# A change to a kernel

A Trainium2 kernel in raw Bass. Each change is traced through the code before it is run; then its result is given, and at the end why.

## The inputs

From the reference program:

~~~python
D_MODEL = 1024
BATCH = 1
SEQ = 512
DEPTH = 1
CONV_W = D_MODEL // 2
N_HEADS = 8
HEAD_DIM = (D_MODEL - CONV_W) // N_HEADS
ATTN_W = N_HEADS * HEAD_DIM
IN_COLS = 3 * CONV_W + 3 * ATTN_W
CONV_K = 3
D_FF = 2816
PLE_DIM = 256
DILATED_PAIRS = ((128, 1), (512, 4), (2048, 16))
BLOCK = 128
EPS = 1e-6
MIX_WIDTH = D_MODEL
A_HEADS = 4
A_DV = MIX_WIDTH // 2 // A_HEADS
A_DK = A_DV // 2
B_HEADS = 4
B_DV = MIX_WIDTH // 2 // B_HEADS
B_DK = B_DV // 2
A_QK = A_HEADS * A_DK
A_V = A_HEADS * A_DV
B_QK = B_HEADS * B_DK
B_V = B_HEADS * B_DV
GLA_RANK = 16
GLA_GATE_TEMP = 16.0
CONV_W_2 = 3
CHUNK = 64
IN_WIDTHS = (2 * A_QK, A_V, A_V, 4 * A_HEADS, B_QK, B_QK, B_V, B_V, 2 * GLA_RANK)
IN_COLS_2 = 2 * A_QK + A_V + A_V + 4 * A_HEADS + B_QK + B_QK + B_V + B_V + 2 * GLA_RANK
_drawn_inputs = setup_inputs
def setup_inputs(seed=0):
    out = dict(first_inputs(seed))
    for name, value in second_inputs(seed + 1).items():
        if name != "x":
            out[name + "_2"] = value
    return out
def setup_inputs(seed=0):
    import zlib
    import numpy as np
    out = dict(_drawn_inputs(seed))
    spreads = {}
    factors = {'conv_b': 7.12,
     'ffn_conv_b': 8.0,
     'g_ple': 6.096,
     'mlstm_conv_b_2': 4.954,
     'mlstm_norm_2': 3.201,
     'gla_b_2': 34.865,
     'ffn_conv_b_2': 6.084,
     'gla_norm_2': 5.644}
    for name, (base, spread) in spreads.items():
        noise = np.random.default_rng([zlib.crc32(name.encode()), seed]).standard_normal(out[name].shape)
        drawn = base * np.exp(spread * noise) if base else spread * noise
        out[name] = __import__('jax').numpy.asarray(drawn.astype(out[name].dtype))
    for name, factor in factors.items():
        out[name] = (out[name] * factor).astype(out[name].dtype)
    return out
~~~

## The kernel

This version passes the check below. Parts that the changes do not touch are left out, as marked.

~~~python
from contextlib import ExitStack
import concourse.bass as bass
from concourse import mybir
F32 = mybir.dt.float32
F32R = mybir.dt.float32r
ALU = mybir.AluOpType
ACT = mybir.ActivationFunctionType
P = 128
T = 512
NT = T // P
D = 1024
DK = D // P
# ... lines 13 to 17 left out
HD = 64
H2 = 4
DV = 128
UW = 8 * P
NS = 6
# ... lines 23 to 37 left out
NPRM = _param_columns()
class Stage:
    def __init__(self, sem, base):
        self.sem = sem
        self.base = base
UNITS = {}
# ... lines 44 to 49 left out
        UNITS[name] = (at, n)
# ... lines 51 to 56 left out
def tokens(j, n=1):
    return slice(j * P, (j + n) * P)
def build(nc, dram, out):
    ctx = ExitStack()
    with ctx:
        base = [(nc.sbuf_base + 63) // 64 * 64]
        def put(name, shape, dt, at=None):
            size = 4
            for s in shape[1:]:
                size *= s
            if at is None:
                at = base[0]
                base[0] += (size + 31) // 32 * 32
            return nc.alloc_sbuf_tensor_at(name, shape, dt, offset=at)
        KB = 1024
        X = put("X", [P, DK, T], F32)
# ... lines 73 to 75 left out
        A_at = base[0]
# ... lines 77 to 79 left out
        RAW = put("RAW", [P, NS, UW], F32)
        WL = put("WL", [P, NS, UW], F32R, WL_at)
        WH = put("WH", [P, NS, UW], F32R)
        TMP_at = base[0]
        TMP = put("TMP", [P, 4, T], F32)
        PAD = put("PAD", [P, 2, T + 2], F32)
        ACC = put("ACC", [P, T], F32)
        SQ = put("SQ", [P, 2, T], F32)
        RS = put("RS", [P, T], F32)
# ... lines 89 to 94 stand in the diff
        YL = put("YL", [P, DK, T], F32R, S_at + 16 * KB)
        YC = put("YC", [P, CK, T], F32, S_at + 8 * KB)
        QT = put("QT", [P, CK, T], F32, S_at + 32 * KB)
        KT = put("KT", [P, CK, T], F32, S_at + 40 * KB)
        V = put("V", [P, NT, CW], F32, S_at + 48 * KB)
        BT = put("BT", [P, H1, T], F32, S_at + 56 * KB)
        YA = put("YA", [P, NT, CW], F32, S_at + 72 * KB)
        SC = put("SC", [P, 2, T], F32, S_at + 80 * KB)
        PT = put("PT", [P, 2, T], F32, S_at + 84 * KB)
# ... lines 104 to 111 left out
        GH = put("GH", [P, DK, T], F32R, S_at)
        GL = put("GL", [P, DK, T], F32R, S_at + 16 * KB)
        R = S_at + 32 * KB
        VB = put("VB", [P, NT, CW], F32, R)
        YB = put("YB", [P, H2, T], F32, R + 8 * KB)
        AO = put("AO", [P, NT, CW], F32, R + 16 * KB)
        KQT = put("KQT", [P, 2, 2, T], F32, R + 24 * KB)
        XG = put("XG", [P, 2, T], F32, R + 32 * KB)
        SAB = put("SAB", [P, 2, 2, T], F32, R + 32 * KB)
        LVB = put("LVB", [P, 2, 2, T], F32, R + 40 * KB)
        STB = put("STB", [P, 2, T], F32, R + 44 * KB)
        LM = put("LM", [P, 7 * HD], F32, R + 48 * KB)
        AK = put("AK", [P, 2, T], F32, R + 52 * KB)
# ... lines 125 to 135 stand in the diff
        PS = ctx.enter_context(nc.psum_tensor("PS", [P, 8, T], F32))
        pb = [PS[:, i, :] for i in range(8)]
        def sem(name):
            return ctx.enter_context(nc.semaphore(name))
        def prm(name, i=0, rows=slice(0, P)):
            return PRM[rows, PCOLS[name] + i:PCOLS[name] + i + 1]
# ... lines 142 to 146 left out
        def ge(eng, s, v, more=0):
            if isinstance(s, Stage):
                s, more = s.sem, more + s.base
            eng.wait_ge(s, v + more)
        def wait(eng, s, i, per, v):
            if per * i + v > 0:
                ge(eng, s, per * i + v)
# ... lines 154 to 165 stand in the diff
        s_hi = sem("s_hi")
        s_split = sem("s_split")
        s_used = sem("s_used")
        s_xin = [sem(f"s_xin{i}") for i in range(4)]
# ... lines 170 to 193 left out
        for w in ("pad", "t1", "ta", "t3", "act", "up", "h", "sh", "sl"):
            s_chunk = sem(f"s_ffn_{w}")
            FS["ffn"][w], FS["ffn2"][w] = Stage(s_chunk, 0), Stage(s_chunk, FC)
        s_pin, s_ph, s_pl, s_pgt, s_sg, s_pm, s_ppj, s_pp = (
# ... lines 198 to 203 stand in the diff
        s_ybr = sem("s_ybr")
        s_y2p = sem("s_y2p")
        STAB = (TMP[:, 2:4, :], STB)
# ... lines 207 to 211 left out
        (s_sel, s_row, s_rw8, s_gabs, s_stk, s_stt, s_cols, s_dup, s_msk, s_gpr, s_lax, s_la, s_xg, s_lm) = (
            sem(f"s_{w}") for w in ("sel", "row", "rw8", "gabs", "stk", "stt", "cols", "dup", "msk", "gpr", "lax",
                                      "la", "xg", "lm"))
        s_vb, s_aof, s_dd, s_ee, s_lv, s_gs, s_gb, s_sad, s_sao, s_go, s_oc, s_ybq = (
            sem(f"s_{w}") for w in ("vb", "aof", "dd", "ee", "lv", "gs", "gb", "sad", "sao", "go", "oc", "ybq"))
        s_apad, s_a1, s_a3, s_aqk, s_br, s_va, s_zero = (
            sem(f"s_{w}") for w in ("apad", "a1", "a3", "aqk", "br", "va", "zero"))
        s_bc, s_ms2, s_ad, s_w, s_sw, s_mo, s_hb, s_hf, s_hst, s_gn, s_y2t, s_y2h, s_y2l = (
# ... lines 220 to 229 left out
        def _(sp):
            def load_x(k):
                sp.dma_start(X[:, k:k + 2, :], dram["x"][:, k:k + 2, :]).then_inc(s_xin[k // 2], 16)
            load_x(0)
            sp.dma_start(PRM[:], dram["params"]).then_inc(s_prm, 16)
            for u in range(NU):
                slot, width = u % NS, width_of(u)
                if u >= NS:
                    sp.wait_ge(s_used, u - NS + 1)
                sp.dma_start(RAW[:, slot, 0:width], dram["w"][u, :, 0:width]).then_inc(s_raw[slot], 16)
                if u < 3:
                    load_x(2 * u + 2)
                if u == 0:
                    sp.dma_start(CST[:], dram["consts"]).then_inc(s_cst, 16)
                if u == 3:
                    sp.dma_start(BT[:], dram["bias"]).then_inc(s_bt, 16)
# ... lines 246 to 250 left out
        def _(pool):
            def split(u):
                slot, width = u % NS, width_of(u)
                if u >= NS:
                    pool.wait_ge(s_used, u - NS + 1)
                pool.wait_ge(s_raw[slot], 16 * (u // NS + 1))
                nc.gpsimd.tensor_scalar(WH[:, slot, 0:width], RAW[:, slot, 0:width], 1.0, 1.0, ALU.mult, ALU.mult
                                        ).then_inc(s_hi, 1)
                pool.wait_ge(s_hi, u + 1)
                nc.gpsimd.tensor_tensor(WL[:, slot, 0:width], RAW[:, slot, 0:width],
                                        WH[:, slot, 0:width].bitcast(F32), ALU.subtract).then_inc(s_split, 1)
# ... lines 262 to 299 stand in the diff
                                        ALU.subtract).then_inc(s_y2p, 1)
            split_range(UNITS["wo2"][0] + NS, UNITS["ffn2"][0] + NS)
            def over_rms(n, mix, done, tiles):
# ... lines 303 to 310 left out
        def _(pe):
# ... lines 312 to 315 left out
            def ready(u):
                pe.wait_ge(s_split, u + 1)
# ... lines 318 to 326 left out
            def col_unit(u, o, hi, lo, each=None):
                return col_tiles(u, range(DK), range(DK), o, hi, lo, each)
# ... lines 329 to 438 left out
            nc.tensor.matmul(pb[0], INVD, ACC[:], start=True, stop=True).then_inc(s_ycms, 1)
# ... lines 440 to 450 left out
            for m in range(WB, DK):
                ready(UNITS["wo"][0] + m)
                ge(pe, s_x["ffn"], m - WB + 1)
                col_unit(UNITS["wo"][0] + m, pb[m % WB], YH, YL).then_inc(s_used, 1)
            def ffn(f, norm, down, free):
                S, u0 = FS[f], UNITS[f][0]
                def chunk(c):
                    for w, s in enumerate((S["pad"], S["up"])):
# ... lines 459 to 461 left out
                        col_unit(u, pb[2 * (c % FB) + w], AH, AL).then_inc(s_used, 1)
# ... lines 463 to 499 left out
            for m in range(DK):
                u = UNITS["pgate"][0] + m
                ready(u)
# ... lines 503 to 506 left out
                col_unit(u, pb[m % 2], AH, AL, s_gl["ple"] if m == 0 else None).then_inc(s_used, 1)
            def key_query_units(pair, bank):
                for n in range(2):
# ... lines 510 to 519 stand in the diff
                u = UNITS["bva"][0] + n
                ready(u)
                row_unit(u, n, GH, GL, each=s_gl["mix2"]).then_inc(s_used, 1)
            u = UNITS["small"][0]
            ready(u)
            pe.wait_ge(s_pgt, DK)
            col_unit(u, pb[0], GH, GL, s_gl["mix2"]).then_inc(s_used, 1)
            statistic("mix2", True, bank=2)
            for n in range(2, 4):
                u = UNITS["bvb"][0] + n - 2
                ready(u)
                row_unit(u, n, GH, GL).then_inc(s_used, 1)
                if n == 2:
                    pe.wait_ge(s_row, 1)
# ... lines 534 to 563 stand in the diff
                    kq = level(3 + m) if m < 6 else KQT[:, p, :, :]
                    for u in range(2):
                        c = slice(j * P + u * HD, j * P + (u + 1) * HD)
# ... lines 567 to 571 left out
                if n:
                    pe.wait_ge(s_sao, n)
                for l, c in ((2, tokens(j)), (1, tokens(j ^ 1)), (0, slice(2 * P, T) if j < 2 else slice(0, 2 * P))):
                    kq = level(l)
                    for hh in range(2):
                        r = slice(hh * HD, (hh + 1) * HD)
                        ins = nc.tensor.matmul(PS[:, 2 + hh, c], kq[r, 0, tokens(j)], kq[r, 1, c],
                                               start=True, stop=True)
                ins.then_inc(s_gb, 1)
            def mix_step(n):
                p, j = divmod(n, NT)
# ... lines 583 to 591 stand in the diff
                        ins = nc.tensor.matmul(PS[:, 6 + hh, tokens(i)], SAB[:, n % 2, hh, tokens(i)],
# ... lines 593 to 621 stand in the diff
            def stabilisers(h):
                if h == 0:
                    pe.wait_ge(s_zero, 32)
# ... lines 625 to 631 left out
            def lstm_scores(n):
                h, j = divmod(n, NT)
                hp, ht = (h % 2) * HD, h // 2
                if n == 0:
                    pe.wait_ge(s_aqk, 4)
                    pe.wait_ge(s_sao, 2 * NT)
                if n >= 2:
                    pe.wait_ge(s_sw, 2 * (n - 1))
                nc.tensor.matmul(pb[2 + n % 2], AK[hp:hp + HD, ht, tokens(j)], AQ[hp:hp + HD, ht, :],
                                 start=True, stop=True).then_inc(s_ms2, 1)
# ... lines 642 to 648 stand in the diff
                    pe.wait_ge(s_sw, 2 * n + d + 1)
                    tiles = range(j, NT) if d == 0 else range(0, j + 1)
                    for i in tiles:
                        m = NT * d + i
                        first = j == (0 if d == 0 else i) and m % 3 == 0
                        ins = nc.tensor.matmul(state_bank(d, i), WT[:, n % 2, d, tokens(i)], VA[:, j, h, :],
                                               start=first, stop=(j == NT - 1), skip_group_check=True)
                ins.then_inc(s_mo, 1)
            def output_gate(n):
                m, third = divmod(n, 3)
                u = UNITS["br"][0] + m
                if third == 0:
                    ready(u)
# ... lines 662 to 668 stand in the diff
                    ins.then_inc(s_used, 1)
            def turn_output(n):
                if n < H2:
# ... lines 672 to 676 left out
                src = YB[:, n, :] if n < H2 else YM[:, n - H2, :]
# ... lines 678 to 720 left out
            for m in range(WB, DK):
                ready(u0 + m)
                pe.wait_ge(s_mix, m - WB + 1)
                col_unit(u0 + m, pb[m % WB], YH, YL).then_inc(s_used, 1)
# ... lines 725 to 729 left out
        def _(act):
            n_ac = [0]
            def link(ins):
                n_ac[0] += 1
                ins.then_inc(s_ac, 1)
                act.wait_ge(s_ac, n_ac[0])
            A = nc.scalar.activation
            def norm_tile(n, gain, i, per, j, hi, x=None, split=True):
                src = at(X, i, j, per) if x is None else x
# ... lines 739 to 756 left out
            def head_root(u):
                act.wait_ge(s_hms, u + 1)
                q = u < CK
                A(SC[:, u % 2, :], pb[2 + u % 2], ACT.Sqrt, bias=EPS64_C if q else EPS_C,
                  scale=1.0 if q else 1.0 / HD).then_inc(s_hsd, 1)
# ... lines 762 to 797 left out
            for n in range(steps + 1):
# ... lines 799 to 803 left out
                if n >= 1:
# ... lines 805 to 809 left out
                    A(PT[:, m % 2, 0:w], pb[4 + m % 2][:, 0:w], ACT.Copy).then_inc(s_ptc, 1)
# ... lines 811 to 820 left out
            A(TMP[:, 3, :], pb[0], ACT.Sqrt, bias=EPS_C, scale=float(D) / CW).then_inc(s_ycsd, 1)
            for j in range(CK):
                act.wait_ge(s_yn, j + 1)
                A(YH[:, j, :], SC[:, j % 2, :], ACT.Copy).then_inc(s_ynh, 1)
            act.wait_ge(s_yt, 1)
            act.wait_ge(s_yl, CK)
            for b in range(CK):
                A(YH[:, CK + b, :], pb[4 + b], ACT.Copy, scale=prm("g_oa", b)).then_inc(s_yh, 1)
# ... lines 829 to 832 left out
            def ffn(f, norm, func, down):
                S = FS[f]
                norm_root(norm)
                def chunk(i, j):
                    wait(act, S["pad"], i, 2, j + 1)
                    wait(act, S["h"], i, 2, j - 1)
                    A(TMP[:, j, :], PAD[:, j, 0:T], ACT.Identity, bias=prm_at("fcb" + sfx, 0, i, 2, j),
                      scale=prm_at("fcw" + sfx, 0, i, 2, j)).then_inc(S["t1"].sem, 1)
                    wait(act, S["t3"], i, 2, j + 1)
                    A(TMP[:, j, :], TMP[:, j, :], func).then_inc(S["act"].sem, 1)
                    wait(act, S["h"], i, 2, j + 1)
                    A(at(SH, i, j, 2), TMP[:, 2 + j, :], ACT.Copy).then_inc(S["sh"].sem, 1)
# ... lines 845 to 848 left out
                if f == "ffn":
                    ge(act, S["sl"], FC)
                    act.dma_start(PIN[:], dram["p"]).then_inc(s_pin, 16)
                    act.wait_ge(s_pin, 16)
                    for q in range(2):
                        A(PH[:, q, :], PIN[:, q, :], ACT.Copy).then_inc(s_ph, 1)
# ... lines 855 to 865 left out
            for m in range(DK):
# ... lines 867 to 870 left out
                A(PP[:, m, :], pb[PBANK[m % 4]], ACT.Copy).then_inc(s_pp, 1)
                if m == 3:
                    norm_root("ple")
                    act.dma_start(SAB[64:96, 1, 1, :], dram["gla_w"]).then_inc(s_sel, 16)
            for m in range(DK + 2):
                if m < DK:
                    act.wait_ge(s_pgt, m + 1)
                    A(SG[:, m, :], TMP[:, m % 2, :], ACT.Sigmoid).then_inc(s_sg, 1)
                if m >= 2:
# ... lines 880 to 885 stand in the diff
            link(A(ROW[1], SQ[32:40, 0, :], ACT.Identity, bias=prm("gfb", 0, slice(32, 40))))
            link(A(ROW[2], ROW[1], ACT.Abs))
            link(A(ROW[2], ROW[2], ACT.Exp, scale=-1.0))
# ... lines 889 to 921 stand in the diff
                d = DIST[p][l % 2].rearrange("p d (n s w) -> p d n s w", s=2, w=b)
                A(d[:, :, :, 0, :], d[:, :, :, 0, :], ACT.Exp, scale=-1.0 / 16.0)
                A(d[:, :, :, 1, :], d[:, :, :, 1, :], ACT.Exp, scale=1.0 / 16.0).then_inc(s_ee, 1)
            def conv_first_tap(m):
                dst = (AQ if m < 2 else AK)[:, m % 2, :]
                act.wait_ge(s_apad, m + 1)
                A(dst, PAD[:, 0, 0:T], ACT.Identity, bias=prm("mcb", m), scale=prm("mcw", m)).then_inc(s_a1, 1)
# ... lines 929 to 932 left out
            def heads_out(p):
                act.wait_ge(s_go, NT * (p + 1))
                act.wait_ge(s_lv, NL * (p + 1))
                A(YB[:, 2 * p:2 * p + 2, :], PS[:, 6:8, :], ACT.Copy).then_inc(s_oc, 1)
            def far_copied(n):
                act.wait_ge(s_gb, n + 1)
                if n >= 2:
                    act.wait_ge(s_go, n - 1)
# ... lines 941 to 960 stand in the diff
                for m in taps.get(l, ()):
# ... lines 962 to 980 stand in the diff
                    A(YH[:, H2 + m, :], BR[:, m, :], ACT.Copy).then_inc(s_y2h, 1)
            def high_turned(heads):
                for m in heads:
                    act.wait_ge(s_y2t, H2 + m + 1)
                    A(YH[:, m, :], pb[TBANK[H2 + m]], ACT.Copy, scale=prm("mnorm", m)).then_inc(s_y2h, 1)
            def stabilisers_copied(h):
                act.wait_ge(s_bc, h + 1)
                act.wait_ge(s_ybq, 1)
# ... lines 989 to 991 left out
                for d in range(2):
                    A(STAB[h % 2][:, d, :], pb[d], ACT.Copy).then_inc(s_bcc, 1)
# ... lines 994 to 1000 left out
            for n in range(NT * H2 + 1):
                if n < NT * H2:
# ... lines 1003 to 1005 left out
                    for d in range(2):
# ... lines 1007 to 1011 left out
                        A(WT[:, n % 2, d, tokens(j)], WT[:, n % 2, d, tokens(j)], ACT.Exp).then_inc(s_w, 1)
# ... lines 1013 to 1025 left out
                if n == 3 * H2 + 1:
# ... lines 1027 to 1029 left out
                    act.wait_ge(s_ybq, 2)
                    A(MSS[:, 0:3 * NT], MSS[:, 0:3 * NT], ACT.Sqrt, bias=EPS_C, scale=1.0 / DV).then_inc(s_gn, 1)
# ... lines 1032 to 1037 left out
            act.wait_ge(s_ybq, 3)
            A(MSS[:, 3 * NT:], MSS[:, 3 * NT:], ACT.Sqrt, bias=EPS_C, scale=1.0 / DV).then_inc(s_gn, 1)
            high_turned(range(3, 4))
            for m in range(DK):
                act.wait_ge(s_used, UNITS["wo2"][0] + m + 1)
                norm_tile("post", None, m // 2, 2, m % 2, None, x=pb[m % WB], split=False)
                A(MIX[:, m, :], pb[m % WB], ACT.Copy, scale=prm("post2", m)).then_inc(s_mix, 1)
# ... lines 1045 to 1049 left out
        def _(dve):
            V_ = nc.vector
            n_vc = [0]
            def link(ins):
                n_vc[0] += 1
                ins.then_inc(s_vc, 1)
                dve.wait_ge(s_vc, n_vc[0])
            def low(n, gain, i, per, j, hi, lo):
# ... lines 1058 to 1180 left out
            def ffn(f, norm, down):
# ... lines 1182 to 1184 left out
                def up(i, j):
                    wait(dve, s_used, i, 4, u0 + 2 * j + 2)
                    wait(dve, S["sl"], i, 2, j - 1)
                    V_.tensor_tensor(TMP[:, 2 + j, :], pb[2 * ((2 * i + j) % FB) + 1], RS[:], ALU.mult).then_inc(S["up"].sem, 1)
                def chunk(i, j):
# ... lines 1190 to 1197 left out
                    V_.scalar_tensor_tensor(t, PAD[:, j, 1:T + 1], prm_at("fcw" + sfx, FC, i, 2, j), t,
                                            ALU.mult, ALU.add).then_inc(S["ta"].sem, 1)
                    wait(dve, S["ta"], i, 2, j + 1)
                    V_.scalar_tensor_tensor(t, PAD[:, j, 2:T + 2], prm_at("fcw" + sfx, 2 * FC, i, 2, j), t,
                                            ALU.mult, ALU.add).then_inc(S["t3"].sem, 1)
# ... lines 1203 to 1209 left out
                    V_.tensor_tensor(at(SL, i, j, 2), TMP[:, 2 + j, :], at(SH, i, j, 2).bitcast(F32),
                                     ALU.subtract).then_inc(S["sl"].sem, 1)
# ... lines 1212 to 1236 left out
            for m in range(DK + 2):
                if m < DK:
# ... lines 1239 to 1241 left out
                    V_.tensor_tensor(TMP[:, m % 2, :], pb[m % 2], RS[:], ALU.mult).then_inc(s_pgt, 1)
                if 1 <= m <= DK:
# ... lines 1244 to 1247 left out
                    V_.tensor_tensor(X[:, n, :], X[:, n, :], SG[:, n, :], ALU.add).then_inc(s_x["mix2"].sem, 1)
                if m >= 2:
                    g4(m - 2)
            link(V_.memset(PAD[:, :, T + 1:T + 2], 0.0))
            norm_reciprocal("mix2", 2)
# ... lines 1253 to 1271 stand in the diff
                dve.wait_ge(s_used, UNITS[f"kq{pair}"][0] + 2)
# ... lines 1273 to 1289 stand in the diff
            dve.wait_ge(s_lm, 16)
            def distance(p, l):
                b = (BIG + SMALL)[l]
                if l == 0:
                    dve.wait_ge(s_xg, 2 * (p + 1))
                if l >= 2:
                    dve.wait_ge(s_lv, NL * p + l - 1)
                x = CUM[p].rearrange("p d (n w) -> p (d n) w", w=2 * b)
                ref = x[:, :, b - 1:b].to_broadcast([P, T // b, 2 * b])
                V_.tensor_tensor(DIST[p][l % 2].rearrange("p d (n w) -> p (d n) w", w=2 * b), x, ref,
                                 ALU.subtract).then_inc(s_dd, 1)
            def decayed(p, l):
# ... lines 1302 to 1304 left out
                if l == 0:
                    dve.wait_ge(s_dup, 2 * (p + 1))
# ... lines 1307 to 1316 left out
            def conv_tile(m):
                dve.wait_ge(s_used, UNITS["aqk"][0] + m + 1)
                if m:
                    dve.wait_ge(s_a3, m)
                V_.tensor_tensor(PAD[:, 0, 1:T + 1], pb[4 + m % 2], RS[:], ALU.mult).then_inc(s_apad, 1)
                dst = (AQ if m < 2 else AK)[:, m % 2, :]
                dve.wait_ge(s_apad, m + 1)
# ... lines 1324 to 1326 left out
                V_.scalar_tensor_tensor(dst, PAD[:, 0, 2:T + 2], prm("mcw", 8 + m), dst,
                                        ALU.mult, ALU.add).then_inc(s_a3, 1)
            masked = TMP[:, 0:2, 0:7 * HD]
            def near_summed(n):
# ... lines 1331 to 1336 left out
                dve.wait_ge(s_sao, n + 1)
                for u in range(2):
                    r = slice(u * HD, (u + 1) * HD)
                    ins = V_.tensor_reduce(SAB[r, n % 2, :, j * P + u * HD:j * P + (u + 1) * HD],
                                           masked[r].rearrange("p h (m c) -> p h c m", c=HD),
                                           mybir.AxisListType.X, ALU.add)
                ins.then_inc(s_sad, 1)
                dve.wait_ge(s_sad, n + 1)
            distance(0, 0)
            distance(0, 1)
            for l in range(NL):
# ... lines 1348 to 1358 stand in the diff
            for l in range(NL):
                decayed(1, l)
                if l + 2 < NL:
# ... lines 1362 to 1370 left out
            def gated(h):
                for i in range(NT):
                    ins = V_.scalar_tensor_tensor(YM[:, h, tokens(i)], YM[:, h, tokens(i)],
                                                  MSS[:, NT * h + i:NT * h + i + 1], AO[:, i, tokens(h)],
                                                  ALU.mult, ALU.mult)
                ins.then_inc(s_ym, 1)
            dve.wait_ge(s_oc, 2)
            for h in range(H2):
                ins = head_squares(YB, h, BSS, TMP[:, 2, :])
                if h < H2 - 1:
# ... lines 1381 to 1387 stand in the diff
            dve.wait_ge(s_go, 2 * NT)
            def exponents(n):
                h, j = divmod(n, NT)
# ... lines 1391 to 1394 left out
                for d in range(2):
                    c = CG[:, j, d, h + H2 * d:h + H2 * d + 1]
                    V_.scalar_tensor_tensor(WT[:, n % 2, d, tokens(j)], STAB[h % 2][:, d, tokens(j)], c, NEG[:, d, :],
                                            ALU.add, ALU.add).then_inc(s_ad, 1)
# ... lines 1399 to 1416 left out
            def state_sum(h):
# ... lines 1418 to 1424 left out
                if h >= 2:
                    ins.then_inc(s_ybq, 1)
            def gate_read(m):
                dve.wait_ge(s_used, UNITS["br"][0] + m + 1)
# ... lines 1429 to 1435 left out
            def low_turned(heads):
                for m in heads:
                    dve.wait_ge(s_y2h, H2 + m + 1)
                    V_.scalar_tensor_tensor(YL[:, m, :], pb[TBANK[H2 + m]], prm("mnorm", m),
                                            YH[:, m, :].bitcast(F32), ALU.mult, ALU.subtract).then_inc(s_y2l, 1)
            for n in range(NT * H2 + 1):
# ... lines 1442 to 1453 left out
                if n == 3 * H2 + 2:
                    yb_gated(range(3, 4))
                    dve.wait_ge(s_gn, 2)
# ... lines 1457 to 1487 left out
def _masks(np):
# ... lines 1489 to 1495 left out
    log = np.where(seen > 0, np.log(np.maximum(seen, 1)), -1e30)
    slopes = 2.0 ** -(8.0 * np.arange(1, H1 + 1) / H1)
    bias = (log[:, None] - slopes[None, :, None] * np.maximum(dist, 0)[:, None]).astype(np.float32)
    masks = np.zeros((P, 7, HD), np.float32)
# ... lines 1500 to 1524 left out
def _layout(np, a):
# ... lines 1526 to 1532 left out
    aqk, av, ao, ag, bq, bk, bv, br, blr = (w2[:, o[i]:o[i + 1]] for i in range(9))
    small = np.zeros((D, P), w2.dtype)
# ... lines 1535 to 1547 left out
    prm = np.zeros((P, NPRM), np.float32)
    def put(name, v, rows=slice(0, P)):
        prm[rows, PCOLS[name]:PCOLS[name] + v.shape[1]] = v
# ... lines 1551 to 1553 left out
    for name, src in (("g_mix", "g_mix"), ("g_ffn", "g_ffn"), ("g_ple", "g_ple"), ("pre2", "norm_mix_pre_2"),
                      ("post2", "norm_mix_post_2"), ("fpre2", "norm_ffn_pre_2"), ("fpost2", "norm_ffn_post_2"),
                      ("g_oc", "g_out_conv"), ("g_oa", "g_out_attn"), ("cb", "conv_b"), ("mcb", "mlstm_conv_b_2"),
                      ("fcb", "ffn_conv_b"), ("fcb2", "ffn_conv_b_2"), ("mnorm", "mlstm_norm_2"),
                      ("gnorm", "gla_norm_2")):
        put(name, cols(g(src).reshape(-1)))
    for name, src in (("cw", "conv_w"), ("mcw", "mlstm_conv_w_2"), ("fcw", "ffn_conv_w"), ("fcw2", "ffn_conv_w_2")):
# ... lines 1561 to 1568 left out
def kernel(**inputs):
# ... lines 1570 to 1573 left out
    w, gw, prm = _layout(np, a)
    consts, bias, masks, sel, neg = _masks(np)
# ... lines 1576 to 1580 left out
    dram = {k: nc.dram_tensor(f"in_{k}", v.shape, F32, kind="ExternalInput").ap() for k, v in arrays.items()}
# ... lines 1582 to 1586 left out
~~~

## The check

Each version is built for the chip and then run in the instruction-level simulator with its race detector on. The run must end, and the outputs must be finite and agree with the reference within bounds. A version can fail by a data race, a semaphore race, a deadlock, NaN or inf, wrong values, a read of memory that it has not written, or a refusal by the build. The simulator fills memory that was never written with NaN and refuses most reads of bytes that still belong to an earlier tile. The race detector takes semaphore waits and drains, with what follows from them, as order. Queue order serves between TensorE's matmuls and transposes, except in the row-tile case below; on another engine it does not order a compute instruction's write after an earlier compute instruction's read, whatever the distance. It also counts as data races, when nothing orders them, two engines on one PSUM bank and 32-partition quadrant, reads included; two matmuls from different row tiles of one tiling mode into one bank and quadrant; and two Pool instructions in which different Q7 cores both read or both write the same 16 partitions, the cores being counted from each operand's start partition. A wait on an engine's compute instruction covers its earlier compute instructions. Most reads of SBUF or PSUM bytes last written under another tensor's name are refused, padding included.

## Change 1, to the kernel above

~~~diff
--- before.py
+++ after.py
@@ -89,6 +89,11 @@
         PRM = put("PRM", [P, NPRM], F32)
         CST = put("CST", [P, 3, P], F32)
         COL = put("COL", [P, 256], F32)
+        VA_at = base[0]
+        VA = put("VA", [P, NT, H2, DV + 1], F32)
+        STK = put("STK", [P, T], F32)
+        SEL = put("SEL", [P, 8 * P], F32)
+        NEG = put("NEG", [P, 2, P], F32)
         assert base[0] <= nc.sbuf_usable_end, (base[0], nc.sbuf_usable_end)
         IDENT, INVD, BONE = (CST[:, i, :] for i in range(3))
         YH = put("YH", [P, DK, T], F32R, S_at)
@@ -125,11 +130,9 @@
         LVS = put("LVS", [P, 7, 2, T], F32, A_at)
         AQ = put("AQ", [P, 2, T], F32, A_at + 28 * KB)
         BR = put("BR", [P, H2, T], F32, A_at)
-        VA = put("VA", [P, NT, H2, DV + 1], F32, A_at + 8 * KB)
         NUM = put("NUM", [P, 2 * NT, DV + 1], F32, A_at + 17 * KB)
         YM = put("YM", [P, H2, T], F32, R + 24 * KB)
-        SEL = put("SEL", [P, 8 * P], F32, R + 48 * KB)
-        NEG = put("NEG", [P, 2, P], F32, R + 32 * KB)
+        ROWS = put("ROWS", [P, 4, T], F32, VA_at)
         WT = put("WT", [P, 2, 2, T], F32, R + 36 * KB)
         MIX = put("MIX", [P, DK, T], F32, S_at + 32 * KB)
         MIX2 = put("MIX2", [P, DK, T], F32, A_at)
@@ -154,12 +157,13 @@
         CG = COL[:, 0:128].rearrange("p (t g r) -> p t g r", t=NT, g=4)
         BSS, MSS, DN, NRM = COL[:, 128:144], COL[:, 144:160], COL[:, 164:172], COL[:, 172:204]
         CUM = (XG, YB[:, 2:4, :])
-        GATE = ((TMP[:, 2, :], TMP[:, 3, :]), (TMP[:, 0, :], TMP[:, 1, :]),
-                (AQ[:, 0, :], AQ[:, 1, :]), (AK[:, 0, :], AK[:, 1, :]))
+        LOGS = (TMP[:, 0:2, :], AQ[:])
+        MINS = (TMP[:, 2:4, :], AK[:])
+        GBANK = (2, 3, 0, 1)
         DIST = ((TMP[:, 2:4, :], AO[:, 0:2, :]), (TMP[:, 2:4, :], KQT[:, 0, :, :]))
         def level(l):
             return LVB[:, l, :, :] if l < 2 else LVS[:, l - 2, :, :]
-        ROW = (AQ[0:8, 0, :], AQ[0:8, 1, :], AK[0:8, 0, :], AK[0:8, 1, :])
+        ROW = tuple(ROWS[0:8, i, :] for i in range(4))
         MROWS = (PAD[0:8, 1, 0:T], SQ[0:8, 0, :])
         EPS_C, EPS64_C, ONE_C = prm("eps", 0), prm("eps", 1), prm("eps", 2)
         s_raw = [sem(f"s_raw{i}") for i in range(NS)]
@@ -198,6 +202,7 @@
             sem(f"s_{w}") for w in ("pin", "ph", "pl", "pgt", "sg", "pm", "ppj", "pp"))
         s_gr = sem("s_gr")
         s_gx = sem("s_gx")
+        s_gm = sem("s_gm")
         s_brr, s_bsr, s_ym, s_yg = sem("s_brr"), sem("s_bsr"), sem("s_ym"), sem("s_yg")
         s_ysr = sem("s_ysr")
         s_num = sem("s_num")
@@ -262,38 +267,18 @@
             def split_range(first, end):
                 for u in range(first, end):
                     split(u)
-            def split_unit(name, n):
-                split(UNITS[name][0] + n)
             split_range(0, UNITS["wo"][0] + NS)
             pool.wait_ge(s_ysr, 1)
             for i in range(NT):
                 nc.gpsimd.tensor_tensor(YA[:, i, :], YA[:, i, :], YS[:, i:i + 1].to_broadcast([P, CW]), ALU.mult
                                         ).then_inc(s_yan, 1)
-            split_range(UNITS["wo"][0] + NS, UNITS["bva"][0])
-            split_unit("bva", 0)
-            split_unit("bva", 1)
-            split_unit("small", 0)
-            split_unit("bvb", 0)
-            split_unit("bvb", 1)
-            split_unit("kq0", 0)
-            split_unit("kq0", 1)
-            for n in range(4):
-                split_unit("ao", n)
-            split_unit("kq1", 0)
-            split_unit("kq1", 1)
-            split_unit("aqk", 0)
-            split_unit("aqk", 1)
-            split_unit("aqk", 2)
-            split_unit("aqk", 3)
-            split_unit("av", 0)
-            for n in range(1, 4):
-                split_unit("av", n)
+            split_range(UNITS["wo"][0] + NS, UNITS["br"][0] + 2)
             pool.wait_ge(s_bsr, 1)
             for h in range(H2):
                 y = YB[:, h, :].rearrange("p (i c) -> p i c", i=NT)
                 r = BSS[:, NT * h:NT * h + NT].rearrange("p (i o) -> p i o", o=1).to_broadcast([P, NT, DV])
                 nc.gpsimd.tensor_tensor(y, y, r, ALU.mult).then_inc(s_ybr, 1)
-            split_range(UNITS["br"][0], UNITS["wo2"][0] + NS)
+            split_range(UNITS["br"][0] + 2, UNITS["wo2"][0] + NS)
             for m in range(H2):
                 pool.wait_ge(s_y2h, m + 1)
                 nc.gpsimd.tensor_tensor(YL[:, H2 + m, :], BR[:, m, :], YH[:, H2 + m, :].bitcast(F32),
@@ -510,10 +495,10 @@
                     u = UNITS[f"kq{pair}"][0] + n
                     ready(u)
                     col_unit(u, pb[bank + n], GH, GL).then_inc(s_used, 1)
-            def decay_gates(pair, bank):
+            def decay_gates(pair):
                 for n in range(2):
                     h = 2 * pair + n
-                    nc.tensor.matmul(pb[bank + n], SAB[64:96, 1, 1, h * P:(h + 1) * P], SQ[64:96, 0, :],
+                    nc.tensor.matmul(pb[GBANK[h]], SAB[64:96, 1, 1, h * P:(h + 1) * P], SQ[64:96, 0, :],
                                      start=True, stop=True).then_inc(s_gpr, 1)
             ge(pe, s_sd["ple"], 1)
             for n in range(2):
@@ -534,30 +519,26 @@
                     pe.wait_ge(s_sel, 16)
                     ge(pe, s_sd["mix2"], 1)
                     pe.wait_ge(s_rcd, 2)
-                    decay_gates(0, 2)
-            pe.wait_ge(s_row, 1)
+                    decay_gates(0)
+                    decay_gates(1)
+            pe.wait_ge(s_gr, H2)
+            pe.wait_ge(s_gm, H2)
             key_query_units(0, 0)
             pe.wait_ge(s_vb, NT)
             for n in range(4):
                 u = UNITS["ao"][0] + n
                 ready(u)
                 row_unit(u, n, GH, GL).then_inc(s_used, 1)
-            pe.wait_ge(s_stk, 1)
-            pe.wait_ge(s_gr, 2)
-            for t in range(NT):
-                ins = nc.tensor.transpose(pb[3][:, tokens(t)], SAB[:, 1, 0, tokens(t)], IDENT)
-            ins.then_inc(s_stt, 1)
+            pe.wait_ge(s_dup, 2)
+            key_query_units(1, 0)
             def level_step(n):
                 p, j = divmod(n, NT)
                 if j == 0:
                     pe.wait_ge(s_lv, NL * (p + 1))
-                    pe.wait_ge(s_dup, 2 * (p + 1))
                 if n == 0:
-                    pe.wait_ge(s_gr, 2)
+                    pe.wait_ge(s_dup, 4)
+                if n == NT:
                     pe.wait_ge(s_cols, 1)
-                if n == 1:
-                    pe.wait_ge(s_aof, NT)
-                    decay_gates(1, 4)
                 if n:
                     pe.wait_ge(s_msk, n)
                 for m in range(7):
@@ -583,9 +564,10 @@
                 pe.wait_ge(s_sad, n + 1)
                 pe.wait_ge(s_sao, n + 1)
                 if j == 0:
-                    pe.wait_ge(s_aof, NT)
                     if p:
-                        pe.wait_ge(s_oc, p)
+                        pe.wait_ge(s_va, NT + 1)
+                    else:
+                        pe.wait_ge(s_aof, NT)
                 for hh in range(2):
                     h = 2 * p + hh
                     for i in range(NT):
@@ -593,29 +575,31 @@
                                                VB[:, j, h * DV:(h + 1) * DV], start=(i == 0 and j == 0),
                                                stop=(i == NT - 1 and j == NT - 1), skip_group_check=True)
                 ins.then_inc(s_go, 1)
-            for p in range(2):
-                if p:
-                    pe.wait_ge(s_gr, H2)
-                    key_query_units(1, 4)
-                    for m in range(4):
-                        u = UNITS["aqk"][0] + m
-                        ready(u)
-                        if m < 2:
-                            pe.wait_ge(s_dup, 4)
-                        else:
-                            pe.wait_ge(s_apad, m - 1)
-                        col_unit(u, pb[4 + m % 2], GH, GL).then_inc(s_used, 1)
+            def level_steps(p):
                 for j in range(NT + 1):
                     if j < NT:
                         level_step(NT * p + j)
                     if j:
                         mix_step(NT * p + j - 1)
+            level_steps(0)
+            pe.wait_ge(s_sao, NT)
+            pe.wait_ge(s_stk, 1)
+            for t in range(NT):
+                ins = nc.tensor.transpose(pb[3][:, tokens(t)], STK[:, tokens(t)], IDENT)
+            ins.then_inc(s_stt, 1)
+            for m in range(4):
+                u = UNITS["aqk"][0] + m
+                ready(u)
+                if m >= 2:
+                    pe.wait_ge(s_apad, m - 1)
+                col_unit(u, pb[4 + m % 2], GH, GL).then_inc(s_used, 1)
             pe.wait_ge(s_apad, 4)
-            pe.wait_ge(s_oc, 2)
+            pe.wait_ge(s_oc, 1)
             for n in range(4):
                 u = UNITS["av"][0] + n
                 ready(u)
                 row_unit(u, n, GH, GL).then_inc(s_used, 1)
+            level_steps(1)
             def state_bank(d, i):
                 n = NT * d + i
                 return PS[:, 4 + n // 3, (n % 3) * (DV + 1):(n % 3 + 1) * (DV + 1)]
@@ -642,7 +626,7 @@
             def lstm_mix(n):
                 h, j = divmod(n, NT)
                 if n == 0:
-                    pe.wait_ge(s_va, NT + 1)
+                    pe.wait_ge(s_oc, 2)
                 if j == 0 and h:
                     pe.wait_ge(s_num, h)
                 for d in range(2):
@@ -662,7 +646,7 @@
                     if m:
                         pe.wait_ge(s_brr, m)
                     else:
-                        pe.wait_ge(s_va, NT + 1)
+                        pe.wait_ge(s_oc, 2)
                 ks = (range(0, 3), range(3, 6), range(6, 8))[third]
                 ins = col_tiles(u, ks, ks, pb[7], GH, GL, start=(third == 0), stop=(third == 2))
                 if third == 2:
@@ -880,6 +864,22 @@
                     norm_tile("mix2", "pre2", (m - 2) // 2, 2, m % 2, GH)
             norm_root("mix2", 2)
             A(RC, pb[3][:, 0:NT], ACT.Sqrt, bias=EPS_C).then_inc(s_rcd, 1)
+            act.dma_start(LM[:], dram["masks"]).then_inc(s_lm, 16)
+            act.dma_start(SEL[:], dram["selectors"]).then_inc(s_zero, 16)
+            act.dma_start(NEG[:], dram["negmask"]).then_inc(s_zero, 16)
+            def gate_abs(g):
+                act.wait_ge(s_gpr, g + 1)
+                A(LOGS[g // 2][:, g % 2, :], pb[GBANK[g]], ACT.Abs, bias=prm("glab", g)).then_inc(s_gr, 1)
+            def gate_exp(p):
+                act.wait_ge(s_gr, 2 * (p + 1))
+                A(LOGS[p], LOGS[p], ACT.Exp, scale=-1.0).then_inc(s_gx, 1)
+            def gate_log(p):
+                act.wait_ge(s_gx, p + 1)
+                A(LOGS[p], LOGS[p], ACT.Ln, bias=ONE_C).then_inc(s_lax, 1)
+            for g in range(H2):
+                gate_abs(g)
+            gate_exp(0)
+            gate_exp(1)
             act.wait_ge(s_row, 1)
             rows = slice(0, 8)
             A(ROW[0], SQ[rows, 0, :], ACT.Identity, bias=prm("gib", 0, rows)).then_inc(s_gabs, 1)
@@ -889,33 +889,19 @@
             def stack_rows():
                 act.wait_ge(s_gabs, 2)
                 for g, src in enumerate((ROW[2], ROW[1], SQ[rows, 1, :], ACC[rows, :])):
-                    ins = A(SAB[32 * g:32 * g + 8, 1, 0, :], src, ACT.Copy)
+                    ins = A(STK[32 * g:32 * g + 8, :], src, ACT.Copy)
                 ins.then_inc(s_stk, 1)
             def gate_columns():
                 act.wait_ge(s_stt, 1)
                 link(A(CG, pb[3].rearrange("p (t g r) -> p t g r", t=NT, g=4)[:, :, :, 0:8], ACT.Copy))
                 A(CG[:, :, 2:4, :], CG[:, :, 2:4, :], ACT.Exp, scale=-1.0).then_inc(s_cols, 1)
-            def gate_exp(h):
-                gate, log = GATE[h]
-                act.wait_ge(s_gpr, h + 1)
-                A(gate, pb[2 * (h // 2) + 2 + h % 2], ACT.Identity, bias=prm("glab", h)).then_inc(s_gr, 1)
-                act.wait_ge(s_gr, h + 1)
-                link(A(log, gate, ACT.Abs))
-                A(log, log, ACT.Exp, scale=-1.0).then_inc(s_gx, 1)
-            def gate_log(h):
-                act.wait_ge(s_gx, h + 1)
-                A(GATE[h][1], GATE[h][1], ACT.Ln, bias=ONE_C).then_inc(s_lax, 1)
-            gate_exp(0)
-            gate_exp(1)
-            A(ROW[2], ROW[2], ACT.Ln, bias=ONE_C[rows]).then_inc(s_rw8, 1)
             gate_log(0)
             gate_log(1)
+            A(ROW[2], ROW[2], ACT.Ln, bias=ONE_C[rows]).then_inc(s_rw8, 1)
             act.wait_ge(s_rc, 2)
             act.wait_ge(s_used, UNITS["bvb"][0] + 2)
             for t in range(NT):
                 A(VB[:, t, :], pb[4 + t], ACT.Copy, scale=RC[:, t:t + 1]).then_inc(s_vb, 1)
-            stack_rows()
-            act.dma_start(LM[:], dram["masks"]).then_inc(s_lm, 16)
             def decay_step(p, l):
                 g, b = NL * p + l, (BIG + SMALL)[l]
                 act.wait_ge(s_dd, g + 1)
@@ -941,20 +927,15 @@
                 A(SAB[:, n % 2, :, :], PS[:, 2:4, :], ACT.Copy).then_inc(s_sao, 1)
             for l in range(NL):
                 decay_step(0, l)
-            gate_columns()
             act.wait_ge(s_used, UNITS["ao"][0] + 4)
             act.wait_ge(s_lv, NL)
             for t in range(NT):
                 A(AO[:, t, :], pb[4 + t], ACT.Sigmoid, scale=RC[:, t:t + 1]).then_inc(s_aof, 1)
-            far_copied(0)
-            gate_exp(2)
-            gate_exp(3)
-            far_copied(1)
-            gate_log(2)
-            gate_log(3)
-            far_copied(2)
-            far_copied(3)
+            stack_rows()
+            for n in range(NT):
+                far_copied(n)
             heads_out(0)
+            gate_columns()
             taps = {3: (0,), 6: (1,), 8: (2, 3)}
             for l in range(NL):
                 decay_step(1, l)
@@ -962,19 +943,15 @@
                     conv_first_tap(m)
             for m in range(4):
                 conv_gate(m)
-            for n in range(NT, 2 * NT):
-                far_copied(n)
-            heads_out(1)
-            act.wait_ge(s_sad, 2 * NT)
-            act.wait_ge(s_go, 2 * NT)
-            act.dma_start(SEL[:], dram["selectors"]).then_inc(s_zero, 16)
-            act.dma_start(NEG[:], dram["negmask"]).then_inc(s_zero, 16)
-            act.wait_ge(s_ybq, 1)
-            A(BSS, BSS, ACT.Sqrt, bias=EPS_C, scale=1.0 / DV).then_inc(s_gn, 1)
             act.wait_ge(s_used, UNITS["av"][0] + 4)
             for t in range(NT):
                 A(VA[:, t, :, 0:DV], pb[4 + t].rearrange("p (h c) -> p h c", h=H2), ACT.Copy,
                   scale=RC[:, t:t + 1]).then_inc(s_va, 1)
+            for n in range(NT, 2 * NT):
+                far_copied(n)
+            heads_out(1)
+            act.wait_ge(s_ybq, 1)
+            A(BSS, BSS, ACT.Sqrt, bias=EPS_C, scale=1.0 / DV).then_inc(s_gn, 1)
             def high_gated(heads):
                 for m in heads:
                     act.wait_ge(s_yg, m + 1)
@@ -1253,19 +1230,24 @@
             rows = slice(0, 8)
             dve.wait_ge(s_used, UNITS["small"][0] + 1)
             V_.tensor_tensor(SQ[:, 0, :], pb[0], RS[:], ALU.mult).then_inc(s_row, 1)
-            V_.memset(SAB[:, 1, 0, :], 0.0)
-            dve.wait_ge(s_rw8, 1)
-            LF, IG, B, BRV = ROW[3], ROW[0], SQ[rows, 1, :], ACC[rows, :]
-            CF, CB, MF, MB = ROW[2], ROW[1], *MROWS
-            link(V_.scalar_tensor_tensor(LF, ROW[1], 0.0, ROW[2], ALU.min, ALU.subtract))
-            V_.tensor_tensor_scan(B, LF, LF, 0.0, ALU.add, ALU.min)
-            link(V_.tensor_tensor_scan(BRV[:, ::-1], LF[:, ::-1], LF[:, ::-1], 0.0, ALU.add, ALU.min))
-            V_.tensor_tensor(CF, IG, B, ALU.subtract)
-            link(V_.tensor_tensor(CB, IG, BRV, ALU.subtract))
-            V_.tensor_tensor_scan(MF, CF, CF, 0.0, ALU.max, ALU.max)
-            link(V_.tensor_tensor_scan(MB[:, ::-1], CB[:, ::-1], CB[:, ::-1], 0.0, ALU.max, ALU.max))
-            V_.tensor_tensor(B, B, MF, ALU.add)
-            V_.tensor_tensor(BRV, BRV, MB, ALU.add).then_inc(s_gabs, 1)
+            V_.memset(STK[:], 0.0)
+            def gate_low(g):
+                dve.wait_ge(s_gpr, g + 1)
+                V_.tensor_scalar(MINS[g // 2][:, g % 2, :], pb[GBANK[g]], prm("glab", g), 0.0, ALU.add, ALU.min
+                                 ).then_inc(s_gm, 1)
+            def gate_rows():
+                dve.wait_ge(s_rw8, 1)
+                LF, IG, B, BRV = ROW[3], ROW[0], SQ[rows, 1, :], ACC[rows, :]
+                CF, CB, MF, MB = ROW[2], ROW[1], *MROWS
+                link(V_.scalar_tensor_tensor(LF, ROW[1], 0.0, ROW[2], ALU.min, ALU.subtract))
+                V_.tensor_tensor_scan(B, LF, LF, 0.0, ALU.add, ALU.min)
+                link(V_.tensor_tensor_scan(BRV[:, ::-1], LF[:, ::-1], LF[:, ::-1], 0.0, ALU.add, ALU.min))
+                V_.tensor_tensor(CF, IG, B, ALU.subtract)
+                link(V_.tensor_tensor(CB, IG, BRV, ALU.subtract))
+                V_.tensor_tensor_scan(MF, CF, CF, 0.0, ALU.max, ALU.max)
+                link(V_.tensor_tensor_scan(MB[:, ::-1], CB[:, ::-1], CB[:, ::-1], 0.0, ALU.max, ALU.max))
+                V_.tensor_tensor(B, B, MF, ALU.add)
+                V_.tensor_tensor(BRV, BRV, MB, ALU.add).then_inc(s_gabs, 1)
             def projected(pair, bank):
                 dve.wait_ge(s_used, UNITS[f"kq{pair}"][0] + 1)
                 V_.tensor_tensor(KQT[:, pair, 0, :], pb[bank], RS[:], ALU.mult).then_inc(s_dup, 1)
@@ -1273,17 +1255,18 @@
                 V_.scalar_tensor_tensor(KQT[:, pair, 1, :], pb[bank + 1], 0.125, RS[:], ALU.mult, ALU.mult
                                         ).then_inc(s_dup, 1)
             def cumulated(g):
-                dve.wait_ge(s_lax, g + 1)
-                gate, L = GATE[g]
                 p, d = divmod(g, 2)
-                c = CUM[p][:, d, :]
-                link(V_.scalar_tensor_tensor(L, gate, 0.0, L, ALU.min, ALU.subtract))
+                dve.wait_ge(s_lax, p + 1)
+                dve.wait_ge(s_gm, g + 1)
+                c, low, log = CUM[p][:, d, :], MINS[p][:, d, :], LOGS[p][:, d, :]
                 if d == 0:
-                    V_.tensor_tensor_scan(c, L, L, 0.0, ALU.add, ALU.min).then_inc(s_xg, 1)
+                    V_.tensor_tensor_scan(c, low, log, 0.0, ALU.add, ALU.subtract).then_inc(s_xg, 1)
                 else:
                     V_.memset(c[:, 0:1], 0.0)
-                    V_.tensor_tensor_scan(c[:, 1:T], L[:, 0:T - 1], L[:, 0:T - 1], 0.0,
-                                          ALU.add, ALU.min).then_inc(s_xg, 1)
+                    V_.tensor_tensor_scan(c[:, 1:T], low[:, 0:T - 1], log[:, 0:T - 1], 0.0,
+                                          ALU.add, ALU.subtract).then_inc(s_xg, 1)
+            for g in range(H2):
+                gate_low(g)
             cumulated(0)
             cumulated(1)
             projected(0, 0)
@@ -1348,11 +1331,14 @@
                 decayed(0, l)
                 if l + 2 < NL:
                     distance(0, l + 2)
+            gate_rows()
+            cumulated(2)
+            cumulated(3)
+            projected(1, 0)
             for n in range(NT):
                 near_summed(n)
-                if n >= 2:
-                    cumulated(n)
-            projected(1, 4)
+            dve.wait_ge(s_stk, 1)
+            V_.memset(VA[:, :, :, DV:DV + 1], 1.0).then_inc(s_va, 1)
             tiles = {2: (0,), 5: (1,), 8: (2, 3)}
             distance(1, 0)
             distance(1, 1)
@@ -1381,7 +1367,6 @@
                     link(ins)
             ins.then_inc(s_ybq, 1)
             dve.wait_ge(s_gb, 2 * NT)
-            V_.memset(VA[:, :, :, DV:DV + 1], 1.0).then_inc(s_va, 1)
             dve.wait_ge(s_gn, 1)
             V_.reciprocal(BSS, BSS).then_inc(s_bsr, 1)
             dve.wait_ge(s_zero, 32)
~~~

### Trace

1. The diff, in order.
 - VA, STK, SEL and NEG become fresh allocations: 8256 + 2048 + 4096 + 1024 = 15424 bytes. ROWS overlays VA.
 - GATE becomes LOGS and MINS: TMP[0:2] and AQ, TMP[2:4] and AK. `GBANK = (2, 3, 0, 1)`. ROW moves to ROWS. New semaphore s_gm.
 - Pool: splits are merged into ranges, with two br units before the s_bsr wait.
 - PE: all four decay gates come together. kq1 goes to banks 0 and 1. The transpose of STK, aqk and av stand between level_steps(0) and level_steps(1). Several waits move.
 - Act: LM, SEL and NEG are loaded early. gate_abs is new; gate_exp and gate_log are rewritten. stack_rows, gate_columns and the VA copies move.
 - DVE: `gate_low`, a deferred `gate_rows`, cumulated scans on low and log, and the VA ones memset moves.

2. Space. X 16384, S region at least 90112 (AK ends at S_at + 88 KB), RAW and WH 49152, TMP 8192, PAD 4128, ACC 2048, SQ 4096, RS 2048, CST 1536, COL 1024. The sizes of the A region and PRM, WL_at and the Bass constructor are in left-out lines. The total and `sbuf_usable_end` therefore cannot both be formed. Growth of 15424 bytes is a risk, but no printed line turns it into a refusal.

3. ROWS over VA. Act and DVE write ROWS rows 0 to 7. The last readers are the Act copies in stack_rows, ending in s_stk. DVE waits `s_stk, 1` before the VA ones memset. Act writes VA after `s_used` of av+4; PE issued av after waiting s_stk, so those reads are complete. VA is then written under its own name before any mix reads it. The overlay holds.

4. STK. DVE clears all of it. Act copies into rows 32g to 32g+7 after `s_gabs, 2`, whose DVE increment follows the memset. PE transposes after s_stk. It writes pb[3] after `s_sao, NT`, so the four far copies have left banks 2 and 3. At n = 4, level_step waits s_cols before bank 3 is rewritten. These accesses are ordered.

5. Does the new scan compute the same sum? With low = min(g, 0) and log = ln(1 + exp(-|g|)), each step gives (low + state) - log. That is the running sum of log-sigmoid, as before. For d = 1, column 0 is zero and columns 1 to T-1 take inputs 0 to T-2. The values agree.

6. Gate buffers. MINS[0] in TMP[2:4] is read by cumulated(0) and cumulated(1); distance(0, 0) overwrites it after `s_xg, 2`. LOGS[1] and MINS[1] wait in AQ and AK until cumulated(2) and (3), and the convolution first tap comes afterwards. In gate_exp(0), Act waits s_gr 2; gate_log(0) waits s_gx 1. Those reads after writes are covered.

7. PSUM banks of the gates. PE runs decay_gates(0) into banks 2 and 3, then decay_gates(1) into banks 0 and 1, each matmul raising s_gpr to 1, 2, 3, 4. Banks 2 and 3 held statistics, cleared by `s_sd["mix2"]` and `s_rcd, 2`. Bank 0 held the small unit, cleared by s_row. The writes are ordered after the earlier reads.

8. Readers of those banks. Previously a single Act instruction read each gate bank. Now there are two readers on different engines. Act: `act.wait_ge(s_gpr, g + 1)` then `A(LOGS[g // 2][:, g % 2, :], pb[GBANK[g]], ACT.Abs, ...)`, raising s_gr. DVE: `dve.wait_ge(s_gpr, g + 1)` then `V_.tensor_scalar(MINS[g // 2][:, g % 2, :], pb[GBANK[g]], ...)`, raising s_gm. Does anything order the two for one g?

9. By hand.
 - g = 0: s_gpr = 1 releases both engines; both read bank 2, all 128 partitions and 512 columns.
 - g = 2: s_gpr = 3 releases both; both read bank 0.
 - g = 3: s_gpr = 4, and both read bank 1.
 Act has no wait on s_gm. DVE has none on s_gr in or before `for g in range(H2): gate_low(g)`. DVE's preceding work waits on the small unit, does the s_row multiply and clears STK. Act's `s_row` wait stands after its four gate_abs calls. DVE's first later wait tied to them is s_lax, inside cumulated, after all four gate_low.

10. Might an indirect edge close it? PE waits `s_gr, H2` and `s_gm, H2` only before key_query_units(0, 0). That protects the next writes to banks 0 and 1 but does not put one reader before the other. The destinations differ, so the conflict is the bank alone. The Trainium skill's PSUM page states that ScalarE and VectorE reading one bank and quadrant together raise PSUM_COLLISION, and that colliding readers mostly get wrong data. The check counts read against read as a data race. All four gate banks are exposed.

11. Remaining order. PE finishes level_steps(0), transposes, and issues aqk; Act reaches gate_columns after heads_out(0), which needs only s_go 4. DVE passes s_stk after its four near sums, since Act runs stack_rows before far_copied, and stack_rows needs s_gabs from gate_rows ahead of near_summed. conv_tile(0) needs aqk 0, which waits on none of its results; aqk 2 needs s_apad 1. av then needs s_apad 4 and `s_oc, 1`, both reachable. No cycle appears.

12. KQT for pair 1. PE waits `s_dup, 2` before reusing banks 0 and 1, and `s_dup, 4` before level step 0 writes there. DVE runs projected(1, 0) before near_summed, so no cycle arises here either.

13. Weighing. Values, overlays and waits elsewhere hold where printed, and the space total stays open. The unordered Act and DVE reads of banks 2, 3, 0 and 1 lack an edge on every schedule. The expected first failure is a PSUM bank conflict between gate_abs and gate_low, reported as a data race.

Verdict before the run: it fails with a data race (chance of passing: 4 in 100).

### Result

The version failed with a data race.

~~~text
PsumBankConflict: PSUM bank conflict (core 0): Activation READ(PS) and the earlier DVE READ(PS) both use PSUM bank 2, partitions 0-31, and nothing orders them: the earlier instruction is DVE instruction #479 and engine Activation is only synchronized with DVE instructions through #477.
Prior Instruction I-10437 : DVE TensorScalarPtr wait:S[s_gpr]>=1 out=[dt.float32@TMP_57_set+1024:[[2048, 128], [1, 512]]] in=[dt.float32@PS_set+1024:[[4096, 128], [1, 512]], dt.float32@PRM_62_set+110:[[292, 128], [1, 1]], 0] op0=AluOpType.add reverse0=False op1=AluOpType.min reverse1=False apply_transpose=False is_tensor_scalar_addr=False is_scalar_tensor_tensor=False is_tensor_tensor_scan=False negate_second_output=False  update:S[s_gm]++1
Current Instruction I-8757 : ACT Activation wait:S[s_gpr]>=1 out=[dt.float32@TMP_57_set:[[2048, 128], [1, 512]]] in=[dt.float32@PS_set+1024:[[4096, 128], [1, 512]], dt.float32@PRM_62_set+110:[[292, 128], [1, 1]], 1, 0] func=ActivationFunctionType.Abs  update:S[s_gr]++1
~~~

## Trying a fix

Steps 8 to 10 found it. DVE #479 is `gate_low(0)`; Activation's `gate_abs(0)` reads the same bank 2. Both wait only for `s_gpr` 1, and Activation knows DVE through #477. Each pair needs one cross-reader wait; `s_gr` in `gate_low` orders all four.

~~~diff
--- before.py
+++ after.py
@@ -1233,5 +1233,5 @@
             V_.memset(STK[:], 0.0)
             def gate_low(g):
-                dve.wait_ge(s_gpr, g + 1)
+                dve.wait_ge(s_gr, g + 1)
                 V_.tensor_scalar(MINS[g // 2][:, g % 2, :], pb[GBANK[g]], prm("glab", g), 0.0, ALU.add, ALU.min
                                  ).then_inc(s_gm, 1)
~~~

The count g + 1 on `s_gr` comes from the Act read of the same bank, itself behind `s_gpr`, so matmul, Act read and DVE read form a chain for all four gates. Act reaches `gate_abs` without needing any `s_gm`, so no cycle appears, and no bytes are added. PE still waits for both readers. Remaining risk lies in the moved DMAs, overlays and later banks, some in left-out lines, which the first stop may have hidden. Chance of passing: 83 in 100.

The patched version passed the check.

The pass confirms that ordering the two readers of each gate bank removes the conflict, and that no second fault of the kinds checked was hidden; the patched version was not run on a chip. The patch cures the fault: each DVE read now follows the Act read of its bank. It gives up the overlap of those two reads, and the DVE read can no longer come first. PE's `s_gr, H2` wait is now implied by `s_gm, H2`.

## Why change 1 failed

The deciding rule is in the check's statement: two engines on one bank and quadrant conflict unless their accesses are ordered, reads included. Before the change a single Act instruction read each gate bank, so no second reader needed ordering.

A chip would be harmed where the reads overlap, which the shared release by `s_gpr` allows (not run). The skill page that step 10 names measured such overlaps, with mostly wrong data.

The trace in hindsight. The forecast before the first run was right, and steps 8 to 10 decided it.

Step 11 is false in "heads_out(0), which needs only s_go 4": the function also waits `s_lv, NL * (p + 1)`, so `s_lv` at NL for p = 0. Act had already waited for that value before the `AO` copies, so its finding of no cycle stands.

Step 2 left the space total open because allocations are left out. The failing version was built and simulated, so the 15424 bytes fit. Step 12's claim that level step 0 writes banks 0 and 1 rests on left-out lines. The pass of the patched version settles the doubts about the overlay and deadlock for the simulator.

To carry over. When two engines access one PSUM bank in the same 32-partition quadrant, reads included, check that one access is ordered after the other's completion, directly or through a chain of waits. A shared wait on the producing matmul, or a later wait by the next writer on both, does not order the two reads.
